# A change to a kernel

A Trainium2 kernel in Tile. Each change is traced through the code before it is run; then its result is given, and at the end why.

## The inputs

From the reference program:

~~~python
D_MODEL = 1024
BATCH = 1
SEQ = 1024
DEPTH = 1
HEAD_DIM = 64
NA_HEADS = 8
NA_WIDTH = NA_HEADS * HEAD_DIM
NA_KR_MAX = 8
NA_KC = 16
GRID_W = 64
WG_HEADS = 8
WG_KV_HEADS = 2
WG_WIDTH = WG_HEADS * HEAD_DIM
WG_KV_WIDTH = WG_KV_HEADS * HEAD_DIM
WINDOW = 128
WG_BLOCK = 128
N_EXPERTS = 16
EC_CAPACITY_FACTOR = 2
D_FF = 2048
IN_SPLITS = (NA_WIDTH, NA_WIDTH, NA_WIDTH, WG_WIDTH, WG_KV_WIDTH, WG_KV_WIDTH, D_MODEL, D_MODEL)
IN_WIDTH = sum(IN_SPLITS)
LN_EPS = 1e-5
DN_ALPHA = (2 * DEPTH) ** 0.25
DN_BETA = (8 * DEPTH) ** -0.25
NEG_INF = -1e30
kernel_name = "hybrid_natten_wgqa_ecmoe_deepnorm"
_drawn_inputs = setup_inputs
def setup_inputs(seed: int = 0) -> dict:
    key = jax.random.key(seed)
    ks = jax.random.split(key, 17)
    f = jnp.float32
    nrm = lambda k, shape, s: jax.random.normal(k, shape, f) * s
    L = DEPTH
    return {
        "x": nrm(ks[0], (BATCH, SEQ, D_MODEL), 1.0),
        "w_in": nrm(ks[1], (L, D_MODEL, IN_WIDTH), D_MODEL ** -0.5),
        "b_in": nrm(ks[2], (L, IN_WIDTH), 0.01),
        "rpb": nrm(ks[3], (L, NA_HEADS, 2 * NA_KR_MAX - 1, 2 * NA_KC - 1), 0.02),
        "sink": nrm(ks[4], (L, WG_HEADS), 0.5),
        "w_branch_a": nrm(ks[5], (L, NA_WIDTH, D_MODEL), DN_BETA * NA_WIDTH ** -0.5),
        "w_branch_b": nrm(ks[6], (L, WG_WIDTH, D_MODEL), DN_BETA * WG_WIDTH ** -0.5),
        "w_out": nrm(ks[7], (L, D_MODEL, D_MODEL), DN_BETA * D_MODEL ** -0.5),
        "ln1_g": 1.0 + nrm(ks[8], (L, D_MODEL), 0.02),
        "ln1_b": nrm(ks[9], (L, D_MODEL), 0.01),
        "w_router": nrm(ks[10], (L, D_MODEL, N_EXPERTS), D_MODEL ** -0.5),
        "w_gate": nrm(ks[11], (L, N_EXPERTS, D_MODEL, D_FF), D_MODEL ** -0.5),
        "w_up": nrm(ks[12], (L, N_EXPERTS, D_MODEL, D_FF), D_MODEL ** -0.5),
        "w_down": nrm(ks[13], (L, N_EXPERTS, D_FF, D_MODEL), DN_BETA * D_FF ** -0.5),
        "ln2_g": 1.0 + nrm(ks[14], (L, D_MODEL), 0.02),
        "ln2_b": nrm(ks[15], (L, D_MODEL), 0.01),
    }
def setup_inputs(seed=0):
    import zlib
    import numpy as np
    out = dict(_drawn_inputs(seed))
    spreads = {}
    factors = {'b_in': 8.0,
     'rpb': 43.795,
     'sink': 8.0,
     'ln1_g': 2.751,
     'ln1_b': 5.488,
     'ln2_g': 8.262,
     'ln2_b': 16.474}
    for name, (base, spread) in spreads.items():
        noise = np.random.default_rng([zlib.crc32(name.encode()), seed]).standard_normal(out[name].shape)
        drawn = base * np.exp(spread * noise) if base else spread * noise
        out[name] = __import__('jax').numpy.asarray(drawn.astype(out[name].dtype))
    for name, factor in factors.items():
        out[name] = (out[name] * factor).astype(out[name].dtype)
    return out
~~~

## The kernel

This version passes the check below. Parts that the changes do not touch are left out, as marked.

~~~python
from contextlib import ExitStack
import concourse.bass as bass
import concourse.tile as tile
from concourse import mybir
from concourse._compat import with_exitstack
from concourse.masks import make_identity
F32 = mybir.dt.float32
F32R = mybir.dt.float32r
I32 = mybir.dt.int32
U32 = mybir.dt.uint32
AF = mybir.ActivationFunctionType
ALU = mybir.AluOpType
PSUM = bass.MemoryType.PSUM
DRAM = bass.MemoryType.DRAM
P = 128
S = 1024
D = 1024
KD = D // P
HD = 64
GRID = 64
E = 16
CAP = 128
DFF = 2048
ALPHA = 2.0 ** 0.25
EPS = 1e-5
NEG = -1e30
BIG = -3.0e38
FILL = 5
LH, LL = 3, 2
RAW = 13
BG = 2
N1 = 5
TX = (0, 1, 2, 4, 5)
UJ = 3
EXTRA = {7: (("hh", 1), ("yt", 1)), 9: (("hsh", 1), ("hsl", 1)), 10: (("xsh", 2), ("xsl", 2))}
WAIT = (7, 9, 10)
NA = 5
ZB = 2
SEQ = [0, 0, 0, 0, 0, 1, 0, 1, 1]
# ... lines 40 to 42 left out
MAN = {mybir.EngineType.Pool, mybir.EngineType.DVE}
TP = (0, 1, 2, 3, 4, 5)
N2 = 3
AH = (0, 2, 2, 1, 2, 2, 0, 0)
@with_exitstack
def encoder_block(ctx, tc, x, w_in, b_in, rpb, sink, w_branch_a, w_branch_b, w_out, ln1_g, ln1_b,
# ... lines 49 to 57 left out
    drm = ctx.enter_context(tc.tile_pool(name="drm", bufs=1, space=DRAM))
    ya_d = drm.tile([512, S], F32, name="ya_d")
    yb_d = drm.tile([512, S], F32, name="yb_d")
    g_d = drm.tile([2 * D, S], F32, name="g_d")
    rp_d = drm.tile([8, GRID, 15 * P], F32, name="rp_d")
    h_d = drm.tile([S, D], F32, name="h_d")
    acc_d = drm.tile([S, D], F32, name="acc_d")
    cst = ctx.enter_context(tc.tile_pool(name="cst", bufs=1))
    stat = ctx.enter_context(tc.tile_pool(name="stat", bufs=4))
    def f32(ap):
        return ap.bitcast(F32)
    ident = cst.tile([P, P], F32, name="ident")
    make_identity(nc, ident)
    p1 = ctx.enter_context(ExitStack())
    wp = p1.enter_context(tc.tile_pool(name="wp", bufs=2, side="right"))
    def wchunk(src, shape):
        raw = wp.tile(shape, F32, name="wraw", tag="wraw", bufs=3)
        nc.sync.dma_start(raw, src)
        hi = wp.tile(shape, F32R, name="whi", tag="whi")
        nc.scalar.activation(hi, raw, AF.Copy)
        lo = wp.tile(shape, F32R, name="wlo", tag="wlo")
        nc.vector.tensor_tensor(lo, raw, f32(hi), op=ALU.subtract)
        return hi, lo
    def w_in_raw(c):
        raw = wp.tile([P, KD, P], F32, name="wraw", tag="wraw", bufs=3)
        nc.sync.dma_start(raw, win[:, c * P:(c + 1) * P].rearrange("(k p) e -> p k e", p=P))
        return raw
    def w_in_split(raw):
        hi = wp.tile([P, KD, P], F32R, name="whi", tag="whi")
        nc.scalar.activation(hi, raw, AF.Copy)
        lo = wp.tile([P, KD, P], F32R, name="wlo", tag="wlo")
        nc.vector.tensor_tensor(lo, raw, f32(hi), op=ALU.subtract)
        return hi, lo
    att = p1.enter_context(ExitStack())
    pp = att.enter_context(tc.tile_pool(name="pp", bufs=2, space=PSUM))
    acp = att.enter_context(tc.tile_pool(name="acp", bufs=1))
    xp = att.enter_context(tc.tile_pool(name="xp", bufs=1))
    tbp = att.enter_context(tc.tile_pool(name="tbp", bufs=2))
    qkv = att.enter_context(tc.tile_pool(name="qkv", bufs=1))
    spp = att.enter_context(tc.tile_pool(name="spp", bufs=2))
    prp = att.enter_context(tc.tile_pool(name="prp", bufs=2))
    evp = att.enter_context(tc.tile_pool(name="evp", bufs=4))
    psc = att.enter_context(tc.tile_pool(name="psc", bufs=1, space=PSUM))
    ptp = att.enter_context(tc.tile_pool(name="ptp", bufs=3, space=PSUM))
    pvp = att.enter_context(tc.tile_pool(name="pvp", bufs=1, space=PSUM))
    ctx.enter_context(tc.manual_schedule(engines={mybir.EngineType.PE}))
    xT = {}
    for h in range(2):
        for part in ("hi", "lo"):
            xT[part, h] = xp.tile([P, KD, 512], F32R, name="xT" + part + str(h))
    def x_load(t):
        xt = qkv.tile([P, D], F32, name="xt", tag="k", bufs=6)
        nc.sync.dma_start(xt, x2[t * P:(t + 1) * P, :])
        return xt
    def x_tile(xt, t):
        for h in range(2):
            pt = ptp.tile([P, 4, P], F32, name="pt")
            for j in range(4):
                nc.tensor.transpose(pt[:, j, :], xt[:, (4 * h + j) * P:(4 * h + j + 1) * P], ident)
            sl = slice((t % 4) * P, (t % 4 + 1) * P)
            dst = xT["hi", t // 4][:, 4 * h:4 * h + 4, sl]
            nc.scalar.activation(dst, pt, AF.Copy)
            nc.vector.tensor_tensor(xT["lo", t // 4][:, 4 * h:4 * h + 4, sl], pt, f32(dst), op=ALU.subtract)
    held = {}
    wq, raws = [], []
    def load_raw(n):
        while len(raws) < n and wq:
            c = wq.pop(0)
            raws.append((c, w_in_raw(c)))
    def fetch():
        load_raw(1)
        if raws:
            c, raw = raws.pop(0)
            held["w", c] = w_in_split(raw)
        load_raw(1)
    order = [16, 17, 12, 13]
    brow = acp.tile([34, P], F32, name="brow")
# ... lines 135 to 145 left out
    bps = ptp.tile([P, 4, P], F32, name="pt")
    nc.tensor.transpose(bps[:, 0, :34], brow, ident[:34, :34])
    bcol = acp.tile([P, 34], F32, name="bcol")
    nc.vector.tensor_copy(bcol, bps[:, 0, :34])
    def proj(c, nh):
        hi, lo = held["w", c]
        ps = pp.tile([P, 512], F32, name="pj")
        n = 0
        for a, part in ((hi, "hi"), (hi, "lo"), (lo, "hi")):
            for k in range(KD):
                nc.tensor.matmul(ps, a[:, k, :], xT[part, nh][:, k, :], start=(n == 0), stop=(n == 3 * KD - 1))
                n += 1
                yield ps
    def na_table(h):
        t = tbp.tile([P, 23, GRID], F32, name="nat", tag="tb")
# ... lines 161 to 172 left out
    def kside(ps, c, half, khh, kll, sl):
        lo, hi = half * HD, (half + 1) * HD
        src, b = ps[lo:hi], bcol[lo:hi, c:c + 1]
        for o in (half, 1 - half):
            nc.scalar.activation(khh[o * HD:(o + 1) * HD, sl], src, AF.Identity, bias=b)
        for o in range(2):
            nc.vector.scalar_tensor_tensor(kll[o * HD:(o + 1) * HD, sl], src, b, f32(khh[lo:hi, sl]),
                                           op0=ALU.add, op1=ALU.subtract)
    def qside(ps, c, half, qs):
        lo, hi = half * HD, (half + 1) * HD
        o = 1 - half
        src, b = ps[lo:hi], bcol[lo:hi, c:c + 1]
        nc.scalar.activation(qs[lo:hi], src, AF.Identity, bias=b)
        nc.vector.scalar_tensor_tensor(qs[o * HD:(o + 1) * HD], src, b, f32(qs[lo:hi]),
                                       op0=ALU.add, op1=ALU.subtract)
    def k_unit(key, c, nh):
        if nh == 0:
            held[key] = ([qkv.tile([P, S], F32R, name="khh", tag="k", bufs=6) for _ in range(2)],
                         [qkv.tile([P, S], F32R, name="kll", tag="k", bufs=6) for _ in range(2)])
        for ps in proj(c, nh):
            yield
        for half in range(2):
            kside(ps, c, half, held[key][0][half], held[key][1][half], slice(nh * 512, (nh + 1) * 512))
        done.add((key, nh))
    def q_unit(key, c, nh):
        for ps in proj(c, nh):
            yield
        for half in range(2):
            qs = qkv.tile([P, 512], F32R, name="qs", tag="q", bufs=8)
            held.setdefault(key, {})[half, nh] = qs
            qside(ps, c, half, qs)
        done.add((key, nh))
    def v_unit(key, c, nh):
        for ps in proj(c, nh):
            yield
        vt = evp.tile([P, 512], F32, name="vt", tag="e")
        nc.scalar.activation(vt, ps, AF.Identity, bias=bcol[:, c:c + 1])
        def finish():
            pt = ptp.tile([P, 4, P], F32, name="pt")
            for j in range(4):
                nc.tensor.transpose(pt[:, j, :], vt[:, j * P:(j + 1) * P], ident)
            v = qkv.tile([P, 4, 2, P], F32R, name="vs", tag="v", bufs=4)
            p4 = pt.rearrange("p t (h d) -> p t h d", h=2)
            nc.scalar.activation(v[:, :, :, :HD], p4, AF.Copy)
            nc.vector.tensor_tensor(v[:, :, :, HD:], p4, f32(v[:, :, :, :HD]), op=ALU.subtract)
            held.setdefault(key, []).append(v)
            done.add((key, nh))
        later.append([8, finish])
    def g_unit(c, nh):
        for ps in proj(c, nh):
            yield
        gt = evp.tile([P, 512], F32, name="gt", tag="e")
        nc.scalar.activation(gt, ps, AF.Identity, bias=bcol[:, c:c + 1])
        nc.sync.dma_start(g_d[(c - 18) * P:(c - 17) * P, nh * 512:(nh + 1) * 512], gt)
# ... lines 227 to 250 left out
    def units(f, *a):
        return [(f, a + (nh,)) for nh in range(2)]
    def qkv_units(i):
        return units(q_unit, ("q", i), i) + units(k_unit, ("k", i), 4 + i) + units(v_unit, ("v", i), 8 + i)
    gates = [u for d in range(8) for c in (18 + d, 26 + d) for u in units(g_unit, c)]
    def wg_steps(kv, n):
# ... lines 257 to 261 left out
        W = nk * P
        o = {}
        def scores(g0):
            if g0 == 0:
                o["mx"] = stat.tile([P, 4], F32, name="mx")
                o["st"] = stat.tile([P, 4, 4], F32, name="st")
                o["s"] = spp.tile([P, 4, 384], F32, name="sB", tag="s")
            ps = psc.tile([P, 2, 512], F32, name="sc")
# ... lines 270 to 292 left out
        def turn(b):
            if b == 0:
                o["pT"] = prp.tile([P, 3, 2, 512], F32R, name="pTB", tag="pt")
            if b >= nk:
                return
            pT = o["pT"]
            pt = ptp.tile([P, 4, P], F32, name="pt")
            for g in range(4):
                nc.tensor.transpose(pt[:, g, :], o["s"][:, g, b * P:(b + 1) * P], ident)
            ptf = pt.rearrange("p g q -> p (g q)")
            nc.scalar.activation(pT[:, b, 0, :], ptf, AF.Copy)
            nc.vector.tensor_tensor(pT[:, b, 1, :], ptf, f32(pT[:, b, 0, :]), op=ALU.subtract)
        def out_():
            pT = o["pT"]
            po = pvp.tile([P, 512], F32, name="po")
# ... lines 308 to 313 left out
            y = evp.tile([P, 2, P], F32, name="yB", tag="e")
            for half in range(2):
                tmp = evp.tile([P, 2, P], F32, name="ytmp", tag="e")
# ... lines 317 to 323 left out
    def na_rows(j):
        r0 = [min(max(2 * j + r - 4, 0), 8) for r in range(2)]
        return r0[0], r0[1] + 8 - r0[0]
    def na_steps(i, half, pr):
# ... lines 328 to 336 left out
        def scores(a):
            if a == 0:
                o["s"] = spp.tile([P, 2, 640], F32, name="sA", tag="s")
            j = tiles[a]
            b, n = info[a]
            W = n * GRID
            ps = psc.tile([P, 1024], F32, name="sc")
# ... lines 344 to 351 left out
            st = stat.tile([P, 4], F32, name="sta")
# ... lines 353 to 368 left out
        def turn(a):
            if a == 0:
                o["pT"] = prp.tile([P, 6, 2, 2 * P], F32R, name="pTA", tag="pt")
            pT, s = o["pT"], o["s"][:, a, :]
            u = 0
            while u < len(kts[a]):
                k0 = kts[a][u] - kt0
                m = min(4, len(kts[a]) - u)
                pt = ptp.tile([P, 4, P], F32, name="pt")
# ... lines 378 to 384 left out
        def out_():
            pT = o["pT"]
            po = pvp.tile([P, 512], F32, name="po")
# ... lines 388 to 396 left out
            tmp = evp.tile([P, 2 * P], F32, name="ytmp", tag="e")
            y = evp.tile([P, 2 * P], F32, name="yA", tag="e")
# ... lines 399 to 409 left out
    sinkb = acp.tile([P, 8], F32, name="sinkb")
    nc.scalar.dma_start(sinkb, bass.AP(tensor=sink.tensor, offset=sink.offset, ap=[[0, P], [1, 8]]))
    dist = evp.tile([P, 384], F32, name="dist", tag="e")
# ... lines 413 to 415 left out
    far = evp.tile([P, 384], F32, name="far", tag="e")
    nc.vector.tensor_scalar(far, dist, float(P), 8.0 * NEG, op0=ALU.is_gt, op1=ALU.mult)
    wgt = []
    for kv in range(2):
        t = tbp.tile([P, 4, 384], F32, name="wgt", tag="tb")
# ... lines 421 to 424 left out
    cwin = acp.tile([P, GRID], F32, name="cwin")
    cneg = acp.tile([P, GRID], F32, name="cneg")
    ctmp = acp.tile([P, GRID], F32, name="ctmp")
    cq = acp.tile([P, 1], F32, name="cq")
# ... lines 429 to 439 left out
    for h in range(8):
        rp = prp.tile([GRID, 15, P], F32, name="rp", tag="pt")
# ... lines 442 to 447 left out
    def G(n):
        return [next(g0) for _ in range(n)]
# ... lines 450 to 461 left out
    F = FILL
# ... lines 463 to 489 left out
    rt = ctx.enter_context(tc.tile_pool(name="rt", bufs=1, reuse_waits="tile"))
    rawb = ctx.enter_context(tc.tile_pool(name="rawb", bufs=1, reuse_waits="tile"))
    mid = ctx.enter_context(ExitStack())
    mxp = mid.enter_context(tc.tile_pool(name="mxp", bufs=1, reuse_waits="tile"))
    yhp = mid.enter_context(tc.tile_pool(name="yhp", bufs=1, reuse_waits="tile"))
    br = mid.enter_context(ExitStack())
    gp = br.enter_context(tc.tile_pool(name="gp", bufs=5, reuse_waits="tile"))
    wos = p1.enter_context(tc.tile_pool(name="wos", bufs=4, side="right", reuse_waits="tile"))
    zp = br.enter_context(tc.tile_pool(name="zp", bufs=6, space=PSUM, reuse_waits="tile"))
    mix = []
    for i, part in enumerate(("h", "l")):
        big = [rawb.tile([P, 2048], F32R, name="mixa" + part, tag="raw" + str(NA + 2 * i + u)) for u in range(2)]
        mix.append([[big[d // 4][:, (d % 4) * 512:(d % 4 + 1) * 512] for d in range(8)],
                    [mxp.tile([P, 512], F32R, name="mixb" + part + str(d)) for d in range(8)]])
    yT = {}
    for nm, src in (("b", yb_d), ("a", ya_d)):
        yT[nm] = [[yhp.tile([P, S], F32R, name="y" + part, tag="y" + nm + part + str(k)) for k in range(4)]
                  for part in ("h", "l")]
    def y_load(nm, src):
        for k in range(4):
            raw = gp.tile([P, S], F32, name="yraw", tag="g")
            nc.sync.dma_start(raw, src[k * P:(k + 1) * P, :])
            nc.scalar.activation(yT[nm][0][k], raw, AF.Copy)
            nc.vector.tensor_tensor(yT[nm][1][k], raw, f32(yT[nm][0][k]), op=ALU.subtract)
    y_load("b", yb_d)
    wbr = {}
    def w_load(nm, src, d):
        wbr[nm] = wchunk(src[:, d * P:(d + 2) * P].rearrange("(k p) e -> p k e", p=P), [P, 4, 2 * P])
    sg = {}
    def gate(nm, d):
        o, src = (8, wb2) if nm == "b" else (0, wa2)
        if d % 2 == 0:
            w_load(nm, src, d)
        sg[nm, d] = gp.tile([P, S], F32, name="sg", tag="g")
        nc.sync.dma_start(sg[nm, d], g_d[(o + d) * P:(o + d + 1) * P, :])
        nc.scalar.activation(sg[nm, d], sg[nm, d], AF.Sigmoid)
    def branch(nm, d):
        cs = slice((d % 2) * P, (d % 2 + 1) * P)
        g = sg[nm, d]
        for nh in range(2):
            sl = slice(nh * 512, (nh + 1) * 512)
            hi, lo = wbr[nm]
            z = zp.tile([P, 512], F32, name="z")
# ... lines 533 to 543 left out
    def wo_load(pool, k):
        wor[k] = pool.tile([P, D], F32, name="wraw", tag="wraw", bufs=3 if pool is wp else 4)
        nc.sync.dma_start(wor[k], wo2[k * P:(k + 1) * P, :])
    def wo_split(k):
        nm = "b" if k < 4 else "a"
        hi, lo = (yhp.tile([P, D], F32R, name="wo" + part, tag="y" + nm + part + str(k % 4)) for part in ("h", "l"))
        nc.scalar.activation(hi, wor[k], AF.Copy)
        nc.vector.tensor_tensor(lo, wor[k], f32(hi), op=ALU.subtract)
        return hi, lo
# ... lines 553 to 575 left out
    lnc = mid.enter_context(tc.tile_pool(name="lnc", bufs=1, reuse_waits="tile"))
    lnp = mid.enter_context(tc.tile_pool(name="lnp", bufs=2, reuse_waits="tile"))
    lps = mid.enter_context(tc.tile_pool(name="lps", bufs=2, space=PSUM, reuse_waits="tile"))
    rawa = ctx.enter_context(tc.tile_pool(name="rawa", bufs=1, side="right", reuse_waits="tile"))
    count = [0, 0, 0, 0]
    def rawslot():
        i = count[0] % RAW
        count[0] += 1
        pool = rawa if i < NA else rawb if i < NA + 4 else pools[0]
        return pool.tile([P, 2048], F32, name="raw", tag="raw" + str(i))
    HALF = slice(0, 1024), slice(1024, 2048)
    def load(src, parts=1):
        raw = rawslot()
        r, w = raw.rearrange("p (a b) -> p a b", a=src.shape[1]), src.shape[1] // parts
        for j in range(0, src.shape[1], w):
            nc.sync.dma_start(r[:, j:j + w], src[:, j:j + w])
        return [(raw, slice(0, 2048))] if parts == 1 else [(raw[:, sl], sl) for sl in HALF]
    def load_into(i, after):
        raws = [mtp.tile([P, KD, P], F32, name=n + "raw", tag=n, bufs=b).rearrange("p k d -> p (k d)") for n, b in EXTRA[i]]
        for j, raw in enumerate(raws):
            if after is not None:
                nc.vector.tensor_copy(raw[:, :1], after)
            nc.sync.dma_start(raw, first[i][:, j])
        ahead[i] = list(zip(raws, HALF))
    def gu_src(src, e, f, c):
        return src[0, e, c * 512:(c + 1) * 512, f * 1024:(f + 1) * 1024].rearrange("(k p) f -> p k f", p=P)
    pools = []
    ahead = {}
    def brow_of(pool, v, name):
        t = pool.tile([P, D], F32, name=name)
        nc.scalar.dma_start(t, bass.AP(tensor=v.tensor, offset=v.offset, ap=[[0, P], [1, D]]))
        return t
    g1 = brow_of(lnc, ln1_g, "g1")
    b1 = brow_of(lnc, ln1_b, "b1")
    mhalf = rt.tile([P, 1], F32, name="mhalf")
    nc.gpsimd.memset(mhalf, -0.5)
    wrt = rt.tile([P, KD, E], F32, name="wrt")
    nc.scalar.dma_start(wrt, wr2.rearrange("(k p) e -> p k e", p=P))
    aff = rt.tile([P, 8, E], F32, name="aff")
    srt = [lnc.tile([r, P], F32, name="srt" + str(i)) for i, r in enumerate((80, 80, 48, 48, E, E, 48))]
    for i in (0, 2):
        nc.gpsimd.memset(srt[i], 0.0)
    thr = rt.tile([E, 1], F32, name="thr")
    def norm_stats(z, stt):
        for h in range(2):
            nc.vector.bn_stats(stt[:, 6 * h:6 * h + 6], z[:, h * 512:(h + 1) * 512])
        norm_rest(stt)
    def norm_rest(stt):
        nc.vector.bn_aggr(stt[:, 12:14], stt[:, :12].rearrange("p (c k) -> p c k", k=6))
        nc.vector.tensor_scalar(stt[:, 14:15], stt[:, 13:14], EPS, None, op0=ALU.add)
        nc.gpsimd.tensor_tensor(stt[:, 15:16], stt[:, 14:15], mhalf, op=ALU.pow)
    def norm(z, stt, g, b, o, eng):
        norm_stats(z, stt)
        nc.vector.tensor_scalar(z, z, stt[:, 12:13], stt[:, 15:16], op0=ALU.subtract, op1=ALU.mult)
        nc.vector.tensor_tensor(z, z, g, op=ALU.mult)
        eng.tensor_tensor(o, z, b, op=ALU.add)
    def bitonic(a, b, n, d):
        while d:
            x, y = (v[:n].rearrange("p (n u d) -> p n u d", u=2, d=d) for v in (a, b))
            nc.vector.tensor_tensor(y[:, :, 0, :], x[:, :, 0, :], x[:, :, 1, :], op=ALU.max)
            nc.vector.tensor_tensor(y[:, :, 1, :], x[:, :, 0, :], x[:, :, 1, :], op=ALU.min)
            a, b, d = b, a, d // 2
            yield
        return a
    def sort(x, y, n):
        for r in range(8):
            for h in range(2):
                c, o = x[:n, 64 * h:64 * h + 64], y[:n, 64 * h + 8 * r:64 * h + 8 * r + 8]
                nc.vector.max(o, c)
                if r < 7:
                    nc.vector.match_replace(c, o, c, -2.0)
            yield
        for h, op in ((0, ALU.max), (1, ALU.min)):
            nc.vector.scalar_tensor_tensor(x[:n, 64 * h:64 * h + 64], y[:n, 64:], -1.0, y[:n, :64], op0=ALU.mult, op1=op)
        yield
        return (yield from bitonic(x, y, n, 32))
    def put(dst, q, p, sign):
        for h in range(2):
            sl = slice(64 * h, 64 * h + 64)
            nc.vector.tensor_scalar(dst[q:q + E, sl], p[:, sl], sign * (1.0 - 2.0 * h), None, op0=ALU.mult)
    def merge(n):
        b = srt[5] if held["top"] is srt[4] else srt[4]
        nc.vector.scalar_tensor_tensor(b, n, -1.0, held["top"][:E], op0=ALU.mult, op1=ALU.max)
        held["top"] = yield from bitonic(b, srt[9 - srt.index(b)], E, 64)
# ... lines 660 to 682 left out
    def out_tile(t):
        ts = slice(t * P, (t + 1) * P)
        m = slice((t % 4) * P, (t % 4 + 1) * P)
        xr = lnp.tile([P, D], F32, name="xr")
        nc.sync.dma_start(xr, x2[ts, :])
        z = lnp.tile([P, D], F32, name="z1", bufs=ZB)
        po = [lps.tile([P, 512], F32, name="po1", tag="po1", bufs=4) for _ in range(2)]
        stt = stat.tile([P, 16], F32, name="ln")
# ... lines 691 to 713 left out
        def store():
            nc.scalar.activation(xr, z, AF.Copy, scale=ALPHA)
            nc.scalar.dma_start(h_d[ts, :], z)
            nc.scalar.dma_start(acc_d[ts, :], xr)
# ... lines 718 to 721 left out
    def route_tile(t, h1):
        hT = [lnp.tile([P, 4, P], F32, name="hT" + str(h), bufs=1) for h in range(2)]
        for h in range(2):
            pt = lps.tile([P, 4, P], F32, name="pt1", tag="pt1", bufs=3)
# ... lines 726 to 732 left out
        pl = lps.tile([P, 512], F32, name="pl", tag="pl", bufs=1)
        for k in range(KD):
            nc.tensor.matmul(pl[:, :E], hT[k // 4][:, k % 4, :], wrt[:, k, :], start=(k == 0), stop=(k == KD - 1))
        sm = stat.tile([P, 4], F32, name="sm")
        ex = stat.tile([P, E], F32, name="ex")
# ... lines 738 to 742 left out
        p3 = lps.tile([P, 4, P], F32, name="pt1", tag="pt1", bufs=3)
# ... lines 744 to 749 left out
    def background(n):
        while bg and n:
            if next(bg[0], 0) == 0:
                bg.pop(0)
            n -= 1
# ... lines 755 to 769 left out
    def warm(n):
        wm = lps.tile([P, 4, P], F32, name="pt1", tag="pt1", bufs=3)
        for i in range(n):
            nc.tensor.matmul(wm[:, 0, :], ident, ident, start=(i == 0), stop=(i == n - 1))
# ... lines 774 to 783 left out
    mps = moe.enter_context(tc.tile_pool(name="mps", bufs=2, space=PSUM, reuse_waits="tile"))
    BF16 = mybir.dt.bfloat16
    iot = rt.tile([P, P], F32, name="iot")
    nc.gpsimd.iota(iot, pattern=[[1, P]], base=0, channel_multiplier=-1, allow_small_or_imprecise_dtypes=True)
    tri = rt.tile([P, P], BF16, name="tri")
    nc.vector.tensor_scalar(tri, iot, 0.0, None, op0=ALU.is_gt)
    oneb = rt.tile([P, P], BF16, name="oneb")
    nc.gpsimd.memset(oneb, 1.0)
    out_ = rt.tile([P, 8, E], F32, name="outs")
    onef = out_[:E].rearrange("p t e -> p (t e)")
    nc.gpsimd.memset(onef, 1.0)
    slots = rt.tile([P, P], BF16, name="slots")
    nc.gpsimd.iota(slots, pattern=[[1, P]], base=0, channel_multiplier=0, allow_small_or_imprecise_dtypes=True)
    rhs = rt.tile([P, 8, E, 5], BF16, name="rhs")
    for t in range(8):
        nc.gpsimd.memset(rhs[:, t, :, 1], float(t * P))
    pid = rt.tile([P, 1], F32, name="pid")
    nc.gpsimd.iota(pid, pattern=[[0, 1]], base=0, channel_multiplier=1, allow_small_or_imprecise_dtypes=True)
    nc.vector.tensor_copy(rhs[:, :, :, 0], pid[:, :, None].to_broadcast([P, 8, E]))
    dg = rt.tile([E, E], F32, name="dg")
    nc.vector.tensor_scalar(dg, ident[:E, :E], thr, None, op0=ALU.mult)
    pb = mps.tile([P, 512], F32, name="gu", tag="gu", bufs=4)[:, None, :]
    nc.tensor.matmul(pb[:, 0, :E], onef, dg, start=True, stop=True)
    cmp = rt.tile([P, 8, 2, E], BF16, name="cmp")
    prod = rt.tile([P, 8, 2, E], F32, name="prod")
    slot = rt.tile([P, 8, E], F32, name="slot")
    tmp = iot.rearrange("p (t e) -> p t e", t=8)
    def rank(e0, e1):
        es, n = slice(e0, e1), e1 - e0
        a, thr_b, cm, pr = aff[:, :, es], pb[:, 0:1, es].to_broadcast([P, 8, n]), cmp[:, :, :, es], prod[:, :, :, es]
        nc.vector.tensor_tensor(cm[:, :, 0, :], a, thr_b, op=ALU.is_gt)
        nc.vector.tensor_tensor(cm[:, :, 1, :], a, thr_b, op=ALU.is_equal)
        nc.vector.tensor_tensor(out_[:, :, es], a, thr_b, op=ALU.is_lt)
        pc = mps.tile([P, 4, P], F32, name="mt").rearrange("p a b -> p (a b)")[:, :16 * n]
        pc = pc.rearrange("p (t u e) -> p t u e", t=8, u=2)
        nc.tensor.matmul(pc, tri, cm, start=True, stop=False)
        for t in range(7):
            nc.tensor.matmul(pc[:, t + 1:], oneb, cm[:, t:t + 1].to_broadcast([P, 7 - t, 2, n]), start=False, stop=False)
        for t in range(8):
            nc.tensor.matmul(pc[:, :, 1, :], oneb, cm[:, t:t + 1, 0, :].to_broadcast([P, 8, n]), start=False,
                             stop=(t == 7))
        for u in range(2):
            nc.vector.tensor_tensor(pr[:, :, u], pc[:, :, u], cm[:, :, u], op=ALU.mult)
        nc.vector.tensor_tensor(slot[:, :, es], pr[:, :, 0], pr[:, :, 1], op=ALU.add)
        nc.vector.scalar_tensor_tensor(slot[:, :, es], out_[:, :, es], 4096.0, slot[:, :, es], op0=ALU.mult, op1=ALU.add)
    rank(0, 1)
    nc.vector.tensor_copy(rhs[:, :, :, 2], aff)
    nc.vector.tensor_tensor(tmp, aff, rhs[:, :, :, 2], op=ALU.subtract)
    nc.vector.tensor_copy(rhs[:, :, :, 3], tmp)
    nc.vector.tensor_tensor(rhs[:, :, :, 4], tmp, rhs[:, :, :, 3], op=ALU.subtract)
    row = rt.tile([P, 1], F32, name="row")
    picks = {}
    def choose(e):
        match(e)
        pick(e)
        return fetch_rows(e)
    def match(e):
        oh = rtp.tile([P, 8, P], BF16, name="oh", bufs=1)
        nc.vector.tensor_tensor(oh, slots[:, None, :].to_broadcast([P, 8, P]),
                                slot[:, :, e:e + 1].to_broadcast([P, 8, P]), op=ALU.is_equal)
        picks["oh", e] = oh
    def pick(e):
        oh = picks["oh", e]
        pg = picks["pg", e] = mps.tile([P, 4, P], F32, name="mt")
        for t in range(8):
            nc.tensor.matmul(pg[:, 0, :5], oh[:, t, :], rhs[:, t, e, :], start=(t == 0), stop=(t == 7))
    def fetch_rows(e):
        pg = picks["pg", e]
        g = rtp.tile([P, 8], F32, name="gsl", bufs=4)
        idx = rtp.tile([P, 1], I32, name="idx", bufs=4)
        with nc.allow_low_precision(reason="whole numbers below 1024"):
            nc.vector.tensor_reduce(idx, pg[:, 0, 0:2], axis=mybir.AxisListType.X, op=ALU.add)
        if e == E - 1:
            nc.vector.tensor_reduce(row, pg[:, 0, 0:2], axis=mybir.AxisListType.X, op=ALU.add)
        nc.vector.tensor_copy(g[:, :5], pg[:, 0, :5])
        nc.vector.tensor_tensor(g[:, 5:6], g[:, 2:3], g[:, 3:4], op=ALU.add)
        nc.vector.tensor_tensor(g[:, 6:7], g[:, 5:6], g[:, 4:5], op=ALU.add)
        xg = mtp.tile([P, D], F32, name="xg", tag="xg")
        nc.gpsimd.indirect_dma_start(out=xg, out_offset=None, in_=h_d,
                                     in_offset=bass.IndirectOffsetOnAxis(ap=idx[:, :1], axis=0))
        return g[:, 6:7], idx, xg
    rawp = moe.enter_context(tc.tile_pool(name="rawp", bufs=1, reuse_waits="tile"))
    hlp = moe.enter_context(tc.tile_pool(name="hlp", bufs=1, reuse_waits="tile"))
    mtp = moe.enter_context(tc.tile_pool(name="mtp", bufs=1, reuse_waits="tile"))
    rtp = moe.enter_context(tc.tile_pool(name="rtp", bufs=2, reuse_waits="tile"))
    pools.append(rawp)
    while early:
        i = early.pop(0)
        ahead[i] = load(first[i])
    for i in EXTRA:
        if i not in WAIT:
            load_into(i, None)
    def halves(src, parts=1):
        n = src.shape[1] // 2
        return [(src[:, n * h:n * (h + 1)], parts) for h in range(2)]
    def down_src(s, c):
        r0 = (s % 2) * 1024 + c * 512
        return w_down[0, s // 2, r0:r0 + 512, :].rearrange("(k p) d -> p k d", p=P)
    plan = []
    for s in range(2 * E + 1):
        e, f = divmod(s, 2)
        if s < 2 * E:
            for c in range(2):
                plan += halves(gu_src(w_gate, e, f, c))
        if s:
            for c in range(2):
                plan += halves(down_src(s - 1, c), 2 if s == 2 * E and c else 1)
        for c in range(2 if s < 2 * E else 0):
            if s < 2 * E - 1:
                plan += halves(gu_src(w_up, e, f, c))
            else:
                c0 = f * 1024 + c * 512
                plan += halves(w_up[0, e, :, c0:c0 + 512].rearrange("(k p) f -> p k f", p=P))
    part = {}
    def split_hi(u):
        raws = ahead.pop(u, None) or load(*plan[u])
        hi = hlp.tile([P, 2048], F32R, name="mhi", tag="hi", bufs=LH + 1)
        for src, sl in raws:
            nc.scalar.activation(hi[:, sl], src, AF.Copy)
        part[u] = [raws, hi]
        count[1] += 1
    def split_lo(u):
        raws, hi = part[u]
        lo = hlp.tile([P, 2048], F32R, name="mlo", tag="lo", bufs=LL + 1)
        for src, sl in raws:
            nc.vector.tensor_tensor(lo[:, sl], src, f32(hi[:, sl]), op=ALU.subtract)
        part[u] = [(hi[:, sl], lo[:, sl]) for sl in HALF]
        count[2] += 1
    def unit():
        u = count[3]
        while count[1] < min(u + LH + 1, len(plan)):
            split_hi(count[1])
        while count[2] < min(u + LL + 1, len(plan)):
            split_lo(count[2])
        count[3] += 1
        return part.pop(u)
    def split_half(src, hi, lo, h):
        pt = mps.tile([P, 4, P], F32, name="mt")
        for j in range(4):
            nc.tensor.transpose(pt[:, j, :], src[:, (4 * h + j) * P:(4 * h + j + 1) * P], ident)
        hs = hi[:, 4 * h:4 * h + 4, :]
        nc.scalar.activation(hs, pt, AF.Copy)
        nc.vector.tensor_tensor(lo[:, 4 * h:4 * h + 4, :], pt, f32(hs), op=ALU.subtract)
    def pair(name, bufs):
        return [mtp.tile([P, KD, P], F32R, name=name + u, tag=name + u, bufs=bufs) for u in ("h", "l")]
    def split_T(src, name, bufs):
        p = pair(name, bufs)
        for h in range(2):
            split_half(src, *p, h)
        return p
    def gemm(banks, st, w, k0, first, last):
        for j, (hi, lo) in enumerate(w):
            k = k0 + j
            for b in range(2):
                sl = slice(b * 512, (b + 1) * 512)
                for n, (a, ww) in enumerate(((st[0], hi), (st[0], lo), (st[1], hi))):
                    nc.tensor.matmul(banks[b], a[:, k, :], ww[:, sl], start=(first and j == 0 and n == 0),
                                     stop=(last and j == len(w) - 1 and n == 2))
    def gemm_cols(bank, st, w, j0):
        for j, (hi, lo) in enumerate(w, j0):
            for u in range(2):
                k, sl = 2 * j + u, slice(u * 512, (u + 1) * 512)
                for n, (a, ww) in enumerate(((st[0], hi), (st[0], lo), (st[1], hi))):
                    nc.tensor.matmul(bank, a[:, k, :], ww[:, sl], start=(k == 0 and n == 0), stop=(k == 7 and n == 2))
    st8 = {}
    def down(s):
        e, f = divmod(s, 2)
        if f == 0:
            st8["y", e] = [mps.tile([P, 512], F32, name="yb", tag="yb") for _ in range(2)]
        yb = st8["y", e]
        for q in range(4):
            for j, w in enumerate(unit(), 2 * q):
                if s == 2 * E - 1 and j == 1:
                    split_half(st8["h"], *st8["hs", s], 1)
                gemm(yb, st8["hs", s], [w], j, f == 0 and j == 0, f == 1 and j == 7)
        if f == 1:
            gt, idx, _ = st8["ch", e]
            if e == E - 1:
                st8["y"] = [a.rearrange("p k d -> p (k d)") for a in pair("xs", 2)]
                for b in range(2):
                    hi, lo = (a[:, b * 512:(b + 1) * 512] for a in st8["y"])
                    nc.scalar.activation(hi, yb[b], AF.Copy, scale=gt)
                    nc.vector.scalar_tensor_tensor(lo, yb[b], gt, f32(hi), op0=ALU.mult, op1=ALU.subtract)
                return
            yt = mtp.tile([P, D], F32, name="yt", tag="yt")
            for b in range(2):
                nc.scalar.activation(yt[:, b * 512:(b + 1) * 512], yb[b], AF.Copy, scale=gt)
            nc.gpsimd.indirect_dma_start(out=acc_d, out_offset=bass.IndirectOffsetOnAxis(ap=idx[:, :1], axis=0),
                                         in_=yt, in_offset=None, compute_op=ALU.add)
    for u in range(LH):
        split_hi(u)
    st8["ch", 0] = choose(0)
    split_lo(0)
    split_lo(1)
    rank(1, E)
    for i in WAIT:
        load_into(i, st8["ch", 0][0])
    st8["xs", 0] = split_T(st8["ch", 0][2], "xs", 2)
    def experts(s):
        e, f = divmod(s, 2)
        more = f == 0 and e + 1 < E
        if s < 2 * E:
            gb = [mps.tile([P, 512], F32, name="gu", tag="gu", bufs=4) for _ in range(2)]
            if more:
                match(e + 1)
            for i in range(2):
                gemm(gb, st8["xs", e], unit(), 2 * i, i == 0, False)
        if 0 < s < 2 * E:
            st8["hs", s - 1] = split_T(st8["h"], "hs", 1)
        if s < 2 * E:
            for i in range(2):
                gemm(gb, st8["xs", e], unit(), 4 + 2 * i, False, i == 1)
                if more and i == 0:
                    pick(e + 1)
        if more:
            st8["ch", e + 1] = fetch_rows(e + 1)
        if s:
            down(s - 1)
        if s == 2 * E:
            return
        if f == 1 and e + 1 < E:
            st8["xs", e + 1] = split_T(st8["ch", e + 1][2], "xs", 2)
        if s == 2 * E - 1:
            place = st8["place"] = mtp.tile([P, 8, P], F32R, name="place", tag="xg")
            for t in range(8):
                nc.vector.tensor_scalar(place[:, t, :], slots, float(t * P), row, op0=ALU.add, op1=ALU.is_equal)
        ub = [mps.tile([P, 512], F32, name="gu", tag="gu", bufs=4) for _ in range(2)]
        hh = mtp.tile([P, 1024], F32, name="hh", tag="hh")
        def act(b):
            sl = slice(b * 512, (b + 1) * 512)
            nc.scalar.activation(hh[:, sl], gb[b], AF.Silu)
            nc.vector.tensor_tensor(hh[:, sl], hh[:, sl], ub[b], op=ALU.mult)
        if s < 2 * E - 1:
            for i in range(4):
                gemm(ub, st8["xs", e], unit(), 2 * i, i == 0, i == 3)
            act(0)
            act(1)
        else:
            for c in range(2):
                w = unit()
                w += unit()
                gemm_cols(ub[c], st8["xs", e], w[:UJ], 0)
                if c:
                    st8["hs", s] = pair("hs", 1)
                    split_half(hh, *st8["hs", s], 0)
                gemm_cols(ub[c], st8["xs", e], w[UJ:], UJ)
                act(c)
        st8["h"] = hh
    with tc.manual_schedule(engines={mybir.EngineType.Activation, mybir.EngineType.DVE}):
        for s in range(2 * E + 1):
            experts(s)
    place = st8["place"]
    accs = []
    def acc_load(u):
        a = load(acc_d[u * 2 * P:(u + 1) * 2 * P, :].rearrange("(k p) d -> p k d", p=P), 2)
        accs.extend(r for r, _ in a)
    acc_load(0)
    gb2 = rawslot()
    g2, b2 = gb2[:, :D], gb2[:, D:]
    for dst, v in ((g2, ln2_g), (b2, ln2_b)):
        nc.sync.dma_start(dst, bass.AP(tensor=v.tensor, offset=v.offset, ap=[[0, P], [1, D]]))
    for u in range(1, 4):
        acc_load(u)
    def bank(t):
        if t % 4 < 2:
            return mps.tile([P, 512], F32, name="gu", tag="gu", bufs=4)
        if t % 4 == 2:
            return mps.tile([P, 4, P], F32, name="mt").rearrange("p a b -> p (a b)")
        return mps.tile([P, 512], F32, name="yb", tag="yb")
    halves = [slice(h * 512, (h + 1) * 512) for h in range(2)]
    stts = {}
    def total(t):
        z = [bank(t) for _ in range(2)]
        for h, sl in enumerate(halves):
            nc.tensor.matmul(z[h], ident, accs[t][:, sl], start=True, stop=False)
        for h, sl in enumerate(halves):
            for i in range(2):
                nc.tensor.matmul(z[h], place[:, t, :], st8["y"][i][:, sl], start=False, stop=(i == 1))
        return z
    def stats(t):
        z, stt = total(t), stat.tile([P, 16], F32, name="ln")
        for h in range(2):
            nc.vector.bn_stats(stt[:, 6 * h:6 * h + 6], z[h])
        yield
        nc.vector.bn_aggr(stt[:, 12:14], stt[:, :12].rearrange("p (c k) -> p c k", k=6))
        yield
        nc.vector.tensor_scalar(stt[:, 14:15], stt[:, 13:14], EPS, None, op0=ALU.add)
        nc.gpsimd.tensor_tensor(stt[:, 15:16], stt[:, 14:15], mhalf, op=ALU.pow)
        yield
        for h, sl in enumerate(halves):
            nc.vector.scalar_tensor_tensor(accs[t][:, sl], z[h], stt[:, 12:13], g2[:, sl], op0=ALU.subtract,
                                           op1=ALU.mult)
            if h == 0:
                yield
        yield
        if t in TX:
            nc.scalar.activation(accs[t], accs[t], AF.Copy, scale=stt[:, 15:16])
            (nc.gpsimd if t in TP else nc.vector).tensor_tensor(accs[t], accs[t], b2, op=ALU.add)
        for sl in halves if t not in TX else [slice(0, D)]:
            if t not in TX:
                nc.vector.scalar_tensor_tensor(accs[t][:, sl], accs[t][:, sl], stt[:, 15:16], b2[:, sl], op0=ALU.mult,
                                               op1=ALU.add)
            (nc.scalar if t % 2 else nc.sync).dma_start(out2[t * P:(t + 1) * P, sl], accs[t][:, sl])
        yield
    with tc.manual_schedule(engines=MAN):
        g = [stats(t) for t in range(8)]
        for a in SEQ:
            next(g[a])
_INS = ['x', 'w_in', 'b_in', 'rpb', 'sink', 'w_branch_a', 'w_branch_b', 'w_out', 'ln1_g', 'ln1_b',
        'w_router', 'w_gate', 'w_up', 'w_down', 'ln2_g', 'ln2_b']
_OUTS = [((1, 1024, 1024), 'float32')]
def kernel(**inputs):
    import numpy as _np
    import concourse.bacc as _bacc
    import concourse.tile as _tile
    from concourse import mybir as _mybir
    from concourse.bass_utils import run_bass_kernel_spmd as _run
    nc = _bacc.Bacc("TRN2", target_bir_lowering=False, num_devices=1)
    arrays, args = {}, []
    for name in _INS:
        a = _np.ascontiguousarray(inputs[name])
        arrays[f"in_{name}_dram"] = a
        args.append(nc.dram_tensor(f"in_{name}_dram", a.shape, _mybir.dt.from_np(a.dtype), kind="ExternalInput").ap())
    for i, (shape, dtype) in enumerate(_OUTS):
        dt = _mybir.dt.from_np(_np.dtype(dtype))
        args.append(nc.dram_tensor(f"out_{i}_dram", shape, dt, kind="ExternalOutput").ap())
    with _tile.TileContext(nc) as tc:
        encoder_block(tc, *args)
    r = _run(nc, [arrays], core_ids=[0])
    got = tuple(r.results[0][f"out_{i}_dram"] for i in range(len(_OUTS)))
    return got[0]
~~~

## The check

Each version is built for the chip and then run in the instruction-level simulator with its race detector on. The run must end, and the outputs must be finite and agree with the reference within bounds. A version can fail by a data race, a semaphore race, a deadlock, NaN or inf, wrong values, a read of memory that it has not written, or a refusal by the build. The simulator fills memory that was never written with NaN and refuses most reads of bytes that still belong to an earlier tile. Tile gives a tile its slot at its first write; tiles of one tag take their slots in the order in which the code first writes them, while other ready work may be reordered; a deadlock over slots is found when the kernel is built.

## Change 1, to the kernel above

~~~diff
--- before.py
+++ after.py
@@ -1009,9 +1009,10 @@
                 nc.vector.tensor_scalar(place[:, t, :], slots, float(t * P), row, op0=ALU.add, op1=ALU.is_equal)
         ub = [mps.tile([P, 512], F32, name="gu", tag="gu", bufs=4) for _ in range(2)]
         hh = mtp.tile([P, 1024], F32, name="hh", tag="hh")
+        for b in range(2):
+            nc.scalar.activation(hh[:, b * 512:(b + 1) * 512], gb[b], AF.Silu)
         def act(b):
             sl = slice(b * 512, (b + 1) * 512)
-            nc.scalar.activation(hh[:, sl], gb[b], AF.Silu)
             nc.vector.tensor_tensor(hh[:, sl], hh[:, sl], ub[b], op=ALU.mult)
         if s < 2 * E - 1:
             for i in range(4):
~~~

### Trace

1. The diff, hunk by hunk.
- Added after `hh = mtp.tile(...)`: two `nc.scalar.activation(hh[:, ...], gb[b], AF.Silu)`, reading the two gate banks (PSUM tag "gu", 4 bufs) and writing both 512-column halves of `hh` (SBUF, pool `mtp`, tag "hh").
- Removed from `act(b)`: the same Silu. `act` keeps the DVE multiply of `hh[:, sl]` by `ub[b]`.
- Effect: the first write of `hh` moves from after the up-projection's `unit()` calls to before them, for every s from 0 to 31.

2. Operand legality. Silu reads fp32 [128, 512] from PSUM and writes fp32 to SBUF on ScalarE, exactly the operands of the removed line. The slices 0:512 and 512:1024 match `sl` in `act`. Nothing new for the build to refuse here.

3. Is `gb[b]` complete at the new place? The gate gemm ends with `gemm(gb, st8["xs", e], unit(), 4 + 2 * i, False, i == 1)`, whose last call carries stop. That is issued before `down(s - 1)` and before the Silu, so the data dependency is on already issued matmuls. The up matmuls write the other two "gu" slots. Reading the gate banks earlier also releases them earlier. The values are those of the old order.

4. Is the previous step's `hh` free at the new write? For a middle trip, s = 5: its `hh` needs the one slot of tag "hh" (`mtp` has bufs=1 and the call gives no bufs). The tile of s = 4 is read by `split_T(st8["h"], "hs", 1)`, issued in `experts(5)` before the new Silu. So that release does not depend on anything later. For s = 31, `st8["h"]` of s = 30 is likewise consumed by `split_T` in `experts(31)`. The final `split_half(st8["h"], *st8["hs", s], 1)` in `experts(32)` reads the last `hh`, after which no new `hh` is made. These trips close.

5. Who holds the slot at s = 0? `EXTRA = {7: (("hh", 1), ("yt", 1)), ...}` and 7 is in `WAIT`, so `load_into(7, st8["ch", 0][0])` writes a [P, KD, P] tile of tag "hh" (first by `nc.vector.tensor_copy(raw[:, :1], after)`, then by DMA) before the expert loop. It is kept in `ahead[7]`. Its readers are `split_hi(7)` on ACT and `split_lo(7)` on DVE, because `split_hi` takes `ahead.pop(u, None)`.

6. Which unit is 7? In `plan`, s = 0 gives four gate pieces (units 0 to 3), no down pieces, then four up pieces (units 4 to 7). Unit 7 is the last up unit of s = 0.

7. Has unit 7 been split before the new Silu? With LH = 3 and LL = 2, a call at u splits hi while `count[1] < u + 4` and lo while `count[2] < u + 3`. Gate calls: u = 0 brings hi to 0..3 and lo to 0..2; u = 3 brings hi to 0..6 and lo to 0..5. At s = 0 there is then `fetch_rows(1)`, no `down`, and no `split_T`. So at the Silu, hi of unit 7 and lo of units 6 and 7 are not yet issued. `split_hi(7)` comes in the call with u = 4, `split_lo(7)` in the call with u = 5, both inside the up gemm.

8. May ACT reorder them? The loop stands in `with tc.manual_schedule(engines={mybir.EngineType.Activation, mybir.EngineType.DVE})`, so ACT keeps code order; the Trainium skill also gives ScalarE a strict FIFO queue. The Silu for `gb[0]` needs the "hh" slot. The slot is released only when all accessors of the unit 7 raw are done, among them the `activation(hi[:, sl], src, AF.Copy)` of `split_hi(7)`, which stands behind the Silu on ACT. That is a cycle: Silu waits for the release, the release waits for a copy behind the Silu.

9. Was it open before? The old first write of `hh` was in `act(0)`, after the four up calls u = 4..7, when hi and lo of unit 7 were both already issued. The old order had no cycle; the moved line creates it.

10. Remaining place: the s = 31 branch calls `act(c)` after `gemm_cols`; the DVE multiply follows the Silu through `hh`, so data order holds.

11. Weighing: the values and PSUM use are sound, but the cycle of step 8 is met in the first expert step on any schedule, since ACT order is fixed and tag "hh" has one slot. The forecast is a deadlock over slots, found when the kernel is built.

Verdict before the run: it deadlocks (chance of passing: 3 in 100).

### Result

The version deadlocked.

~~~text
DeadlockException: Deadlock detected!
Tile raw_7956 (needed by I-7957, InstDMACopy from kernel.py::591) is waiting for a slot of tag 'raw7' of pool 'rawb' (bufs=1); all of that tag's slots are held by raw_6954.
Tile raw_7974 (needed by I-7975, InstDMACopy from kernel.py::591) is waiting for a slot of tag 'raw8' of pool 'rawb' (bufs=1); all of that tag's slots are held by raw_6956.
Tile raw_8008 (needed by I-8009, InstDMACopy from kernel.py::591) is waiting for a slot of tag 'raw9' of pool 'rawp' (bufs=1); all of that tag's slots are held by raw_7440.
Tile raw_8035 (needed by I-8036, InstDMACopy from kernel.py::591) is waiting for a slot of tag 'raw10' of pool 'rawp' (bufs=1); all of that tag's slots are held by raw_7442.
Tile raw_8063 (needed by I-8064, InstDMACopy from kernel.py::591) is waiting for a slot of tag 'raw11' of pool 'rawp' (bufs=1); all of that tag's slots are held by raw_7444.
Tile raw_8081 (needed by I-8082, InstDMACopy from kernel.py::591) is waiting for a slot of tag 'raw12' of pool 'rawp' (bufs=1); all of that tag's slots are held by raw_7446.
Tile raw_8099 (needed by I-8100, InstDMACopy from kernel.py::591) is waiting for a slot of tag 'raw0' of pool 'rawa' (bufs=1); all of that tag's slots are held by raw_7803.
Tile raw_8117 (needed by I-8118, InstDMACopy from kernel.py::591) is waiting for a slot of tag 'raw1' of pool 'rawa' (bufs=1); all of that tag's slots are held by raw_7821.
Tile hh_7628 (needed by I-7629, InstActivation from kernel.py::1013) is waiting for a slot of tag 'hh' (without tag= or offset=, a tile's tag is its name) of pool 'mtp' (bufs=1); all of that tag's slots are held by hhraw_7503.
Tile raw_8146 (needed by I-8147, InstDMACopy from kernel.py::591) is waiting for a slot of tag 'raw2' of pool 'rawa' (bufs=1); all of that tag's slots are held by raw_7839.
Tile raw_8164 (needed by I-8165, InstDMACopy from kernel.py::591) is waiting for a slot of tag 'raw3' of pool 'rawa' (bufs=1); all of that tag's slots are held by raw_7878.
[cut]
~~~

## Trying a fix

Step 8 found it: the message's `hh_7628`, needed by I-7629 at line 1013, waits for the one slot held by `hhraw_7503`. Only s = 0 meets that holder, so this repair lets unit 7's splits precede the first Silu there; later steps keep the early Silu.

~~~diff
--- before.py
+++ after.py
@@ -1010,8 +1010,11 @@
         ub = [mps.tile([P, 512], F32, name="gu", tag="gu", bufs=4) for _ in range(2)]
         hh = mtp.tile([P, 1024], F32, name="hh", tag="hh")
-        for b in range(2):
-            nc.scalar.activation(hh[:, b * 512:(b + 1) * 512], gb[b], AF.Silu)
+        if s:
+            for b in range(2):
+                nc.scalar.activation(hh[:, b * 512:(b + 1) * 512], gb[b], AF.Silu)
         def act(b):
             sl = slice(b * 512, (b + 1) * 512)
+            if s == 0:
+                nc.scalar.activation(hh[:, sl], gb[b], AF.Silu)
             nc.vector.tensor_tensor(hh[:, sl], hh[:, sl], ub[b], op=ALU.mult)
         if s < 2 * E - 1:
~~~

At s = 0 the first write of `hh` again follows the calls for u = 4 to 7, so both readers of `hhraw_7503` are issued ahead of it. From s = 1 the previous `hh` is released by `split_T`, issued before the Silu, and the gate banks are complete. No tile is added. The remaining risk is a second cycle in ACT's fixed order that the first one hid; the order of gate, down and Silu shows none. Chance of passing: 94 in 100.

The patched version passed the check.

The run confirms that the build orders every instruction, that the values agree with the reference and that no race is found; the patched version was not run on a chip. The patch cures the fault for the check. It keeps the early Silu for s = 1 to 31 and gives it up at s = 0 only. There the code shows another place: after the call for u = 5, by which both splits of unit 7 are issued. The two parts of the patch were tested together.

## Why change 1 failed

The deciding rule comes from Tile's release of a slot after all accessors of its tile, together with code order on Activation: a first write there closes a cycle if a reader of the slot's holder stands behind it on that engine. Before the change, `act(0)` stood behind all four up calls at s = 0, so `split_hi(7)` was already ahead of the first write of `hh`.

On a chip. The build stops while the instructions are being ordered, so no program exists and nothing reaches a chip.

The trace in hindsight. Step 8 decided it, on the counts of steps 5 to 7; recounted, units 4 to 7, hi through 6 and lo through 5 are right.

Step 1 is false in one place: the Silu "moves from after the up-projection's `unit()` calls to before them, for every s from 0 to 31". At s = 31 the old `act(0)` came after two of the four calls, since each `c` takes two and ends in `act(c)`. The verdict does not rest on it.

Step 4 holds for the later steps: the patched version keeps the early Silu from s = 1 on, and it passed.

To carry over. When the first write of a tile is moved earlier on an engine kept in code order, list every tile that can hold the slot it needs, including prefetch buffers made before the loop. In each trip that meets such a holder, check that none of the holder's accessors stands behind the moved write on that engine or waits for that write in another way.
